# A change to a kernel

A Trainium2 kernel in raw Bass. Each change is traced through the code before it is run; then its result is given, and at the end why.

## The inputs

From the reference program:

~~~python
D_MODEL = 2048
BATCH = 1
SEQ = 256
DEPTH = 1
DEC_BATCH = 8
DEC_SEQ = 1
PAST_LEN = 2048
PAGE_SIZE = 128
HEAD_DIM = 128
H_DN = 8
H_MOBA = 8
W_DN = H_DN * HEAD_DIM
W_MOBA = H_MOBA * HEAD_DIM
W_MIX = W_DN + W_MOBA
CONV_W = 4
CONV_CH = 3 * W_DN
DN_CHUNK = 64
MOBA_BLOCK = 256
MOBA_TOPK = 3
MOBA_Q_CHUNK = 16
N_BUCKETS = 32
MAX_DISTANCE = 128
N_MEM = 256
H_X = 4
W_X = H_X * HEAD_DIM
D_FF = -(-(8 * D_MODEL) // (3 * 256)) * 256
ALPHA = (2 * DEPTH) ** 0.25
BETA_INIT = (8 * DEPTH) ** -0.25
LN_EPS = 1e-5
RMS_EPS = 1e-6
L2_EPS = 1e-6
OFF_ZA = 3 * W_DN
OFF_BA = 4 * W_DN
OFF_AA = OFF_BA + H_DN
OFF_QB = OFF_AA + H_DN
OFF_KB = OFF_QB + W_MOBA
OFF_VB = OFF_KB + W_MOBA
W_IN_COLS = OFF_VB + W_MOBA
kernel_name = 'hybrid_gdn_moba_decoder_step'
~~~

The reference program's inputs, by name, type and shape:

~~~text
x_prompt: float32 [1, 256, 2048]
x_sample: float32 [8, 1, 2048]
cache_k: float32 [1, 160, 128, 8, 128]
cache_v: float32 [1, 160, 128, 8, 128]
cache_mem_k: float32 [1, 8, 256, 4, 128]
cache_mem_v: float32 [1, 8, 256, 4, 128]
state_dn: float32 [1, 8, 8, 128, 128]
state_conv: float32 [1, 8, 3, 3072]
page_table: int32 [8, 16]
mem_prompt: float32 [1, 256, 2048]
w_in: float32 [1, 2048, 7184]
dn_conv_w: float32 [1, 4, 3072]
dn_a_log: float32 [1, 8]
dn_dt_bias: float32 [1, 8]
dn_norm_w: float32 [1, 128]
w_out: float32 [1, 2048, 2048]
rel_bias: float32 [32, 8]
x_wq: float32 [1, 2048, 512]
x_wkv: float32 [1, 2048, 1024]
x_wo: float32 [1, 512, 2048]
ffn_w1: float32 [1, 2048, 11264]
ffn_w2: float32 [1, 5632, 2048]
ln_g: float32 [1, 3, 2048]
ln_b: float32 [1, 3, 2048]
~~~

## The kernel

This version passes the check below. Parts that the changes do not touch are left out, as marked.

~~~python
from contextlib import ExitStack
import math
import numpy as np
import concourse.bass as bass
from concourse import mybir
F32 = mybir.dt.float32
F32R = mybir.dt.float32r
I32 = mybir.dt.int32
U32 = mybir.dt.uint32
ACT = mybir.ActivationFunctionType
ALU = mybir.AluOpType
AXX = mybir.AxisListType.X
ds = bass.ds
P = 128
D_MODEL = 2048
KC = D_MODEL // P
SEQ = 256
NSAMP = 8
T = SEQ + NSAMP
H = 8
HX = 4
N_MEM = 256
PAST = 2048
# ... lines 24 to 84 left out
    def __init__(self, sem, names, start=0):
        self.sem, self.start = sem, start
        self.n = len(names)
        self.order = {name: j + 1 for j, name in enumerate(names)}
        assert len(self.order) == self.n, names
    def at(self, name, i=0):
# ... lines 91 to 93 left out
def wait(eng, steps, name, i=0):
    eng.wait_ge(steps.sem, steps.at(name, i))
def build(nc, a, o):
    ctx = ExitStack()
    with ctx:
        def sb(name, shape, dt=F32, stack=ctx):
            return stack.enter_context(nc.sbuf_tensor(name, shape, dt))
        def sem(name):
            return ctx.enter_context(nc.semaphore(name))
# ... lines 103 to 111 left out
        xh = sb("xh", [P, KC, T], F32R)
        xl = sb("xl", [P, KC, T], F32R)
        raw = sb("raw", [P, 2, KC, P])
        wh = sb("wh", [P, 2, KC, P], F32R)
        wl = sb("wl", [P, 2, KC, P], F32R)
# ... lines 117 to 120 left out
        pj = sb("pj", [P, 32, T], stack=mix)
# ... lines 122 to 135 left out
        brow = sb("brow", [64, 130], stack=mix)
# ... lines 137 to 142 left out
        sraw = sb("sraw", [P, PAST], stack=mix)
# ... lines 144 to 146 left out
        at = 0
# ... lines 148 to 196 left out
        def span(room, at, width, rows_=P):
# ... lines 198 to 262 left out
        at = 0
# ... lines 264 to 289 left out
        psum_g = ctx.enter_context(nc.psum_tensor("psum_g", [P, 2, 512], F32))
        M = ctx.enter_context(nc.psum_tensor("M", [P, 6, 512], F32))
# ... lines 292 to 297 left out
        hi_done, raw_used, mm_done, psum_free = (sem(n) for n in ("hi_done", "raw_used", "mm_done", "psum_free"))
# ... lines 299 to 315 left out
        se_act = steps("se_act", ["rows0"])
# ... lines 317 to 333 left out
        c_pe = steps("c_pe", ["tv", "sc", "tp", "oo"])
        c_act = steps("c_act", ["tv", "e", "tp"])
        c_dve = steps("c_dve", ["big", "mx", "rc", "pr", "oo"])
        z_act, z_dve = (steps(f"z_{e}", [name]) for e, name in (("act", "z"), ("dve", "oz")))
# ... lines 338 to 352 left out
        f_act = steps("f_act", ["sq", "log", "rsq", "hi2", "hi3", "hi0", "hi1"])
        f_dve = steps("f_dve", ["ow", "oz0", "lo2", "lo3", "oz1", "lo0", "lo1"])
# ... lines 355 to 380 left out
        STAGES = {}
# ... lines 382 to 386 left out
        UNITS = 4 * (STAGES["a"][1] + STAGES["b"][1])
# ... lines 388 to 402 left out
        def steps_at(u, place):
# ... lines 404 to 414 left out
            first = {(1, 3): 7, (2, 1): 10, (2, 3): 13, (3, 1): 16}.get((r, place))
# ... lines 416 to 422 left out
        def load_unit(sp, turn, u, src, nk=KC):
            sp.wait_ge(raw_used, turn * 4 + (u + 1))
            sp.dma_start(raw[:, u % 2, 0:nk], src).then_inc(raw_full[u % 2], 16)
        def upper(act, turn, u, nk=KC):
            act.wait_ge(raw_full[u % 2], turn * 32 + 16 * (u // 2 + 1))
            act.wait_ge(mm_done, turn * 4 + (u + 1))
            nc.scalar.copy(wh[:, u % 2, 0:nk], raw[:, u % 2, 0:nk]).then_inc(hi_done, 1)
        def lower(eng, turn, u, nk=KC):
            eng.wait_ge(hi_done, turn * 4 + (u + 1))
            eng.wait_ge(raw_used, turn * 4 + (u + 2))
            eng.tensor_tensor(wl[:, u % 2, 0:nk], raw[:, u % 2, 0:nk], wh[:, u % 2, 0:nk].bitcast(F32),
                                    ALU.subtract).then_inc(raw_used, 1)
        def upper_next(act, turn, u, nk=KC):
            upper(act, turn, u + 1, nk) if u < 3 else upper(act, turn + 1, 0, nk)
        def lower_next(dve, turn, u, nk=KC):
            lower(dve, turn, u + 1, nk) if u < 3 else lower(dve, turn + 1, 0, nk)
        def products(pe, out, s, w_at, x_hi, x_lo, nk, before=lambda k: None, after=lambda k: None, done=None, order=(),
                     read=None, read_at=()):
            order = tuple(order) or tuple(range(nk))
# ... lines 442 to 453 left out
        def unit(pe, turn, u, x_hi, x_lo, width=T, nk=KC, before=lambda k: None, after=lambda k: None, order=(),
                 read=None, read_at=()):
            pe.wait_ge(raw_used, turn * 4 + (u + 3))
            pe.wait_ge(psum_free, turn * 4 + (u + 1))
            products(pe, psum_g[:, u % 2, 0:width], u % 2, lambda w, s, k: w[:, s, k],
                     x_hi, x_lo, nk, before, after, mm_done, order, read, read_at)
        def lower_half(eng, turn, u, half):
            part = slice(half * KC // 2, (half + 1) * KC // 2)
            if not half:
                eng.wait_ge(hi_done, turn * 4 + (u + 1))
                eng.wait_ge(raw_used, turn * 4 + (u + 2))
            ins = eng.tensor_tensor(wl[:, u % 2, part], raw[:, u % 2, part], wh[:, u % 2, part].bitcast(F32), ALU.subtract)
            if half:
                ins.then_inc(raw_used, 1)
        def unit_done(eng, turn, u):
            eng.wait_ge(mm_done, turn * 4 + (u + 3))
        def unit_slots(pe, turn, u, between):
            pe.wait_ge(raw_used, turn * 4 + (u + 3))
            pe.wait_ge(psum_free, turn * 4 + (u + 1))
            out = psum_g[:, u % 2, 0:T]
            for k in range(KC):
# ... lines 475 to 477 left out
                if k == KC - 1:
                    last.then_inc(mm_done, 1)
# ... lines 480 to 483 left out
        KTAIL = 56 - 24
# ... lines 485 to 489 left out
        XH, XL = (lambda k: xh[:, k]), (lambda k: xl[:, k])
# ... lines 491 to 497 left out
        def ffn_bank(u, peeled):
            return BANKS[u] if peeled else psum_g[:, u % 2]
# ... lines 500 to 504 left out
        def mix_room_free(eng):
            wait(eng, f_dve, "lo1")
# ... lines 507 to 519 left out
        def _(sp):
            per = KC // PARTS
            turn, n = STAGES["q"]
            sp.wait_ge(raw_used, 1)
            parts = [slice(per * g, per * (g + 1)) for g in range(PARTS)]
            first, second, third = (w_tile(a["w_in_t"], KTAIL + u) for u in range(3))
            for g, part in enumerate(parts):
                end = g == PARTS - 1
                sp.dma_start(x_in[:, part], a["x_t"][:, part]).then_inc(d_x[g], 16)
                sp.dma_start(raw[:, 0, part], first[:, part]).then_inc(raw_full[0] if end else d_w[g], 16)
                sp.dma_start(raw[:, 1, part], second[:, part]).then_inc(raw_full[1] if end else d_v[g], 16)
            for g, part in enumerate(parts):
# ... lines 532 to 538 left out
            for g, name in enumerate(("ln_g_t", "ln_b_t")):
# ... lines 540 to 580 left out
            def ahead(u):
                load_unit(sp, turn, u, mixer_tile(u) if u < UNITS else w_tile(a["w_out_t"], u - UNITS))
            def load_states(first, last):
                for b in range(first, last):
# ... lines 585 to 621 left out
            for u in range(4):
                sp.wait_ge(raw_used, turn * 4 + (u + 1))
                sp.dma_start(raw[:, u % 2].rearrange("p (k c) n -> p k (c n)", c=4), w_tile(a["x_wo_t"], u))\
                  .then_inc(raw_full[u % 2], 16)
            for s1_, s2_, first, nk in GROUPS:
                turn, n = STAGES[s1_]
                with sp.Fori(0, n) as i:
                    for u in range(4):
                        load_unit(sp, i + turn, u, w_tile(a["w1_t"], i * 4 + (2 * first + u)))
# ... lines 631 to 634 left out
            for g, part in enumerate(LN_PARTS):
# ... lines 636 to 644 left out
        def _(pool):
# ... lines 646 to 655 left out
            def keep_edge(i):
                pool.wait_ge(psum_free, 4 * (turn + i) + 5)
                nc.gpsimd.tensor_copy(edge[:, i:i + 17:8], pj[:, i:i + 17:8, SEQ - 3:T]).then_inc(a_pool.sem, 1)
# ... lines 659 to 700 left out
            pool.wait_ge(psum_free, 4 * turn + FIRST_Z + 2)
            wait(pool, a_pool, "edge", STAGES["a"][1] - 1)
            pool.dma_start(o["kv"][:, 8:16], kv[:, 8:16]).then_inc(e_out, 16)
# ... lines 704 to 709 stand in the diff
                wait(pool, m_act, f"h{b // 2}")
                pool.dma_start(xk[:, b], a["mem_k_t"][b]).then_inc(xk_full, 16)
            wait(pool, x_pe, "ss")
# ... lines 713 to 736 left out
        def _(act):
# ... lines 738 to 744 left out
            for g in range(PARTS):
                part = slice(per * g, per * (g + 1))
                act.wait_ge(d_x[g], 16)
                nc.scalar.copy(xh[:, part], x_in[:, part]).then_inc(s_act.sem, 1)
                act.wait_ge(d_w[g] if g < PARTS - 1 else raw_full[0], 16)
                nc.scalar.copy(wh[:, 0, part], raw[:, 0, part]).then_inc(s_act.sem, 1)
                act.wait_ge(d_v[g] if g < PARTS - 1 else raw_full[1], 16)
                nc.scalar.copy(wh[:, 1, part], raw[:, 1, part]).then_inc(s_act.sem, 1)
            act.sem_inc(hi_done, 2)
            turn, n = STAGES["q"]
            def scaled(u):
                unit_done(act, turn, u)
                nc.scalar.mul(qb[:, u], psum_g[:, u % 2, 0:T], SCALE).then_inc(psum_free, 1)
# ... lines 758 to 760 left out
            unit_done(act, turn, 0)
            for g in range(2):
                act.wait_ge(d_y[g], 16)
            nc.scalar.copy(wh[:, 0, 0:2 * per], raw[:, 0, 0:2 * per]).then_inc(s_act.sem, 1)
            act.wait_ge(d_y[2], 16)
            act.wait_ge(raw_full[0], 32)
            nc.scalar.copy(wh[:, 0, 2 * per:], raw[:, 0, 2 * per:]).then_inc(hi_done, 1)
# ... lines 768 to 801 left out
            nc.scalar.copy(brow[:], M[0:64, 0, 0:130]).then_inc(s_act.sem, 1)
# ... lines 803 to 807 left out
            def project(u):
                unit_done(act, turn, u)
# ... lines 810 to 814 left out
                acc_ = psum_g[:, u % 2]
                if u >= FIRST_Z:
                    j = u - FIRST_Z
                    if j >= 2:
                        wait(act, z_dve, "oz", j - 2)
# ... lines 820 to 826 left out
                else:
                    to = pj[:, u // 4 + 8 * (u % 4)] if u % 4 < 3 else kv[:, u // 4]
                nc.scalar.copy(to, acc_[:, 0:T]).then_inc(psum_free, 1)
            def convolved(i):
# ... lines 831 to 836 left out
                nc.scalar.activation(pj[:, i + 16, 0:SEQ], ct[:, 2, 0:SEQ], ACT.Silu).then_inc(a_act.sem, 1)
# ... lines 838 to 879 left out
            def exps(j):
                wait(act, c_dve, "mx", j)
# ... lines 882 to 896 left out
            for u in range(UNITS):
                if u == UNITS - 2:
                    wait(act, g_dve, "so")
                    nc.scalar.activation(f_tmp[:, 0], so, ACT.Square).then_inc(f_act.sem, 1)
# ... lines 901 to 913 left out
                elif 0 <= i < n and u % 4 == 2:
                    norms(i)
                if 0 <= b < NSAMP and not rows_first:
# ... lines 917 to 923 stand in the diff
                    wait(act, a_act, "silu_s", n - 1)
                    nc.scalar.activation(smp_rs, smp[:, 0:16], ACT.Square).then_inc(n_act.sem, 1)
                elif u == KEY_UNITS + 2:
# ... lines 927 to 953 left out
                if u in (UNITS - 4, UNITS - 3):
                    s = u - (UNITS - 4)
# ... lines 956 to 960 left out
                if u == UNITS - 2:
                    act.preload_act_table_set("natural_log_exp_and_others")
                    wait(act, f_pe, "rms")
                    nc.scalar.activation(f_tmp[:, 1].rearrange("p h b -> p (h b)"), M[:, 4, 256:320], ACT.Ln, bias=RMS_EPS,
                                         scale=1.0 / P).then_inc(f_act.sem, 1)
                    wait(act, f_act, "log")
                    nc.scalar.activation(f_tmp[:, 1], f_tmp[:, 1], ACT.Exp, scale=-0.5).then_inc(f_act.sem, 1)
                    act.preload_act_table(ACT.Silu)
                elif u == UNITS - 1:
                    wait(act, w_dve, "out")
                    for g in range(2):
                        wait(act, f_pe, f"read{2 + g}")
                        nc.scalar.copy(xh[:, 8 + 4 * g:12 + 4 * g], qb[:, 4 * g:4 * g + 4]).then_inc(f_act.sem, 1)
                    wait(act, z_dve, "oz", 3)
                    wait(act, f_dve, "oz0")
                    wait(act, f_pe, "read0")
                    nc.scalar.copy(xh[:, 0:4], pj[:, 0:4]).then_inc(f_act.sem, 1)
# ... lines 978 to 981 left out
                project(u)
                if r == 5:
                    second_chunk(p)
# ... lines 985 to 994 stand in the diff
                    act.wait_ge(sq_added, SUMS[i] + u)
                nc.scalar.activation(xt[:, u % 2], m, ACT.Square).then_inc(sq_made, 1)
            def layer_norm(i, before={}, after={}):
# ... lines 998 to 1002 left out
                for g, part in enumerate(LN_PARTS):
                    if g in before:
                        before[g]()
# ... lines 1006 to 1014 left out
                    nc.scalar.copy(xh[:, part], xf[:, part]).then_inc(l_act.sem, 1)
                    if g in after:
                        after[g]()
            turn, n = STAGES["out"]
            for i in range(n):
# ... lines 1020 to 1025 stand in the diff
                        act.wait_ge(d_mem, 16)
                        nc.scalar.copy(mem_h[:, part], mem_in[:, part]).then_inc(m_act.sem, 1)
                    square(0, turn, 4 * i + u, xf[:, 4 * i + u])
            def memory_keys(u):
                turn, _ = STAGES["wk"]
                unit_done(act, turn, u)
                nc.scalar.copy(mem_k[:, u], psum_g[:, u % 2, 0:N_MEM]).then_inc(psum_free, 1)
            turn, _ = STAGES["wk"]
            upper_next(act, turn, 0)
            layer_norm(0, before={0: lambda: (memory_keys(0), upper_next(act, turn, 1))},
# ... lines 1036 to 1039 left out
            for u in range(4):
                if u:
                    upper_next(act, turn, u)
                unit_done(act, turn, u)
                nc.scalar.mul(xq[:, u], psum_g[:, u % 2, 0:T], SCALE).then_inc(psum_free, 1)
# ... lines 1045 to 1061 left out
            unit_done(act, turn, 3)
            nc.scalar.copy(mem_v[:, 0], psum_g[:, 0]).then_inc(x_act.sem, 1)
# ... lines 1064 to 1066 left out
            nc.scalar.copy(xh[:, 0:4, 0:SEQ], M[:, 0:2].rearrange("p b (h n) -> p (b h) n", h=2)).then_inc(x_act.sem, 1)
# ... lines 1068 to 1071 left out
            nc.scalar.copy(xh[:, 0:4, SEQ:T].rearrange("p h (b g) -> p h b g", g=4),
# ... lines 1073 to 1097 left out
            def weight_sums(turn, u, pair, peeled):
                unit_done(act, turn, u)
# ... lines 1100 to 1102 left out
            def gate(slot, unit_, pair, first):
                act.wait_ge(fx_done, unit_ + 1)
                if not first:
# ... lines 1106 to 1125 left out
            for s1_, s2_, first, nk in GROUPS:
                if s1_ != "w1a":
                    turn, n = STAGES[s1_]
                    with act.Fori(0, n) as i:
                        for u in range(4):
                            upper_next(act, i + turn, u)
                            if u % 2 == 0:
                                unit_done(act, i + turn, u)
                                act.wait_ge(psum_free, i * 4 + (4 * turn + u + 2))
                                nc.scalar.activation(sg[:], psum_g[:, 0, 0:T], ACT.Silu).then_inc(psum_free, 1)
                turn, n = STAGES[s2_]
                last = s2_ == "w2c"
                if not last:
                    with act.Fori(0, n) as i:
                        for u in range(4):
                            upper_next(act, i + turn, u)
                            if s2_ == "w2a":
# ... lines 1143 to 1147 left out
                                nc.scalar.copy(xh[:, ds(i * 4 + u, 1)].rearrange("p a n -> p (a n)"), m).then_inc(up_done, 1)
# ... lines 1149 to 1163 left out
        def _(dve):
            dve.sem_inc(raw_used, 2)
# ... lines 1166 to 1168 left out
            for g in range(PARTS):
                part = slice(per * g, per * (g + 1))
                wait(dve, s_act, f"hx{g}")
                nc.vector.tensor_tensor(xl[:, part], x_in[:, part], xh[:, part].bitcast(F32),
                                        ALU.subtract).then_inc(s_dve.sem, 1)
                wait(dve, s_act, f"hw{g}")
                nc.vector.tensor_tensor(wl[:, 0, part], raw[:, 0, part], wh[:, 0, part].bitcast(F32),
                                        ALU.subtract).then_inc(s_dve.sem, 1)
                wait(dve, s_act, f"hv{g}")
                nc.vector.tensor_tensor(wl[:, 1, part], raw[:, 1, part], wh[:, 1, part].bitcast(F32),
                                        ALU.subtract).then_inc(s_dve.sem, 1)
            wait(dve, s_dve, f"lv{PARTS - 1}")
            dve.sem_inc(raw_used, 2)
            turn, n = STAGES["q"]
            wait(dve, s_act, "h2")
            nc.vector.tensor_tensor(wl[:, 0, 0:2 * per], raw[:, 0, 0:2 * per], wh[:, 0, 0:2 * per].bitcast(F32),
                                    ALU.subtract).then_inc(s_dve.sem, 1)
            dve.wait_ge(hi_done, 3)
            nc.vector.tensor_tensor(wl[:, 0, 2 * per:], raw[:, 0, 2 * per:], wh[:, 0, 2 * per:].bitcast(F32),
                                    ALU.subtract).then_inc(raw_used, 1)
# ... lines 1189 to 1194 left out
            lower_next(dve, turn, 2)
# ... lines 1196 to 1206 left out
            lower_next(dve, turn, 3)
# ... lines 1208 to 1218 left out
            lower_next(dve, turn + 1, 0)
# ... lines 1220 to 1224 left out
            lower_next(dve, turn + 1, 1)
            lower_next(dve, turn + 1, 2)
            lower_next(dve, turn + 1, 3)
# ... lines 1228 to 1244 left out
            head = lambda s, i: pj[:, i + 8 * s]
# ... lines 1246 to 1266 left out
            def delta(p, s):
# ... lines 1268 to 1276 left out
                def quarter(x, q, to=None):
                    to = q if to is None else to
# ... lines 1279 to 1288 left out
                elif s == 1:
                    wait(dve, b_act, "egb", p)
                    vec(nc.vector.tensor_tensor(qd, pj[:, 2 * p:2 * p + 2, P:SEQ], egb, ALU.mult))
# ... lines 1292 to 1369 left out
                elif s == 28:
                    wait(dve, b_act, "rsq", p)
                    vec(nc.vector.scalar_tensor_tensor(pj[:, 2 * p:2 * p + 2, 0:SEQ], oc.rearrange("p (h c) n -> p h (c n)", c=2),
                                                       norm_w[:, 0:1], t1.rearrange("p (h c) n -> p h (c n)", c=2), ALU.mult,
# ... lines 1374 to 1380 stand in the diff
                wait(dve, se_dve, "rows1")
                nc.vector.tensor_reduce(gate, sraw[0:64].rearrange("p (n t) -> p n t", n=BLOCKS), AXX, ALU.add).then_inc(se_dve.sem, 1)
                wait(dve, se_dve, "gate")
# ... lines 1384 to 1412 left out
                nc.vector.tensor_tensor(smp[:, 8:16], smp[:, 8:16], smp_rs[:, 8:16], ALU.mult).then_inc(n_dve.sem, 1)
            def own_products():
                dve.wait_ge(psum_free, 4 * turn + KEY_UNITS + 2)
# ... lines 1416 to 1428 stand in the diff
                        dst = by_turn[:, :, 32 * j:32 * (j + 1)]
                        if n_ == 0:
                            ins = nc.vector.tensor_scalar(dst, block_n, picked[:, j, 0:1], None, ALU.mult)
                        else:
                            ins = nc.vector.scalar_tensor_tensor(dst, block_n, picked[:, j, n_:n_ + 1], dst, ALU.mult, ALU.add)
                    ins.then_inc(e_dve.sem, 1)
            def largest():
                wait(dve, e_pe, "own")
                nc.vector.scalar_tensor_tensor(probs[:, 768:769], M[0:64, 0, 448:449], brow[:, 128:129], brow[:, 129:130],
# ... lines 1438 to 1453 left out
            def scores_max(j):
# ... lines 1455 to 1460 left out
                last.then_inc(c_dve.sem, 1)
                wait(dve, c_dve, "big", j)
                nc.vector.tensor_scalar(astat[:, 0], astat[:, 0], -1.0, None, ALU.mult).then_inc(c_dve.sem, 1)
            def scores_norm(j):
                wait(dve, c_act, "e", j)
                nc.vector.reciprocal(astat[:, 2], astat[:, 1]).then_inc(c_dve.sem, 1)
                wait(dve, c_dve, "rc", j)
                nc.vector.tensor_scalar(att_p[:, 0:P], att_p[:, 0:P], astat[:, 2, 0:1], None, ALU.mult)
                nc.vector.tensor_scalar(att_p[:, P:3 * P], att_p[:, P:3 * P], astat[:, 2, 1:2], None, ALU.mult).then_inc(c_dve.sem, 1)
            def head_out(j):
                wait(dve, c_pe, "oo", j)
                nc.vector.tensor_copy(qb[:, j, 0:SEQ], M[:, D_, 256:512]).then_inc(c_dve.sem, 1)
            def gated(j):
                wait(dve, z_act, "z", j)
                wait(dve, b_dve, "ow", j // 2)
                nc.vector.tensor_tensor(pj[:, j, 0:SEQ], pj[:, j, 0:SEQ], zt[:, j % 2], ALU.mult).then_inc(z_dve.sem, 1)
# ... lines 1477 to 1508 left out
            def sample_gate(half):
                part = slice(4 * half, 4 * half + 4)
                wait(dve, f_dve, "ow")
                wait(dve, z_act, "z", 4 * half + 3)
                nc.vector.tensor_tensor(pj[:, part, SEQ:T], so[:, part], zs[:, part], ALU.mult).then_inc(f_dve.sem, 1)
# ... lines 1514 to 1518 left out
            for u in range(UNITS):
# ... lines 1520 to 1529 left out
                elif u == UNITS - 2:
                    sample_out()
                elif u == UNITS - 1:
                    wait(dve, f_act, "rsq")
                    nc.vector.scalar_tensor_tensor(so, so, norm_w[:, 0:1], f_tmp[:, 1], ALU.mult, ALU.mult).then_inc(f_dve.sem, 1)
                    sample_gate(0)
                inverting = p >= 0 and 1 <= r <= 4
                if inverting:
                    lower_half(dve, turn, u + 1, 0)
                if 1 <= j - 1 < H:
                    head_out(j - 1)
                step(1)
                if u == KEY_UNITS:
                    score_rows()
                if inverting:
                    lower_half(dve, turn, u + 1, 1)
                else:
                    lower(dve, turn, u + 1)
                if j == 1:
                    head_out(0)
                if u == KEY_UNITS + 3:
                    scores_max(0)
                    spread()
                step(2)
                i, c = divmod(u, 4)
                if u == KEY_UNITS + 2:
                    normalise(n - 1)
# ... lines 1557 to 1586 left out
                elif u == UNITS - 4:
                    sample_rows(0)
                elif u == UNITS - 3:
# ... lines 1590 to 1598 left out
            for g in (2, 3, 0, 1):
# ... lines 1600 to 1602 left out
                wait(dve, f_act, f"hi{g}")
                src = pj[:, 4 * g:4 * g + 4] if g < 2 else qb[:, 4 * g - 8:4 * g - 4]
                nc.vector.tensor_tensor(xl[:, 4 * g:4 * g + 4], src, xh[:, 4 * g:4 * g + 4].bitcast(F32),
                                        ALU.subtract).then_inc(f_dve.sem, 1)
# ... lines 1607 to 1620 left out
            def layer_norm(i, between={}):
# ... lines 1622 to 1642 left out
                def low(g):
                    part = LN_PARTS[g]
                    wait(dve, l_act, f"h{g}", ROUND[i])
                    nc.vector.tensor_tensor(xl[:, part], xf[:, part], xh[:, part].bitcast(F32),
# ... lines 1647 to 1668 left out
                    low(4)
                    low(5)
                else:
# ... lines 1672 to 1683 stand in the diff
                if u == 0:
                    dve.wait_ge(d_resid, 16)
                nc.vector.scalar_tensor_tensor(m, m, ALPHA, psum_g[:, u % 2, 0:T], ALU.mult, ALU.add).then_inc(psum_free, 1)
                if u < 4 * n - 1:
# ... lines 1688 to 1694 left out
            layer_norm(0, {"msq": lambda: lower_next(dve, turn, 0), "n1": lambda: lower_next(dve, turn, 1),
                           "n2": lambda: lower_next(dve, turn, 2), "n3": lambda: lower_next(dve, turn, 3),
                           "n5": lambda: lower_next(dve, STAGES["xq"][0], 0)})
            turn, n = STAGES["xq"]
            for u in range(1, 4):
                lower_next(dve, turn, u)
# ... lines 1701 to 1708 left out
            lower_next(dve, turn, 0)
# ... lines 1710 to 1724 left out
            lower_next(dve, turn, 1)
# ... lines 1726 to 1735 left out
            lower_next(dve, turn, 2)
            lower_next(dve, turn, 3)
            unit_done(dve, turn, 3)
            nc.vector.tensor_copy(mem_v[:, 1], psum_g[:, 1]).then_inc(x_dve.sem, 1)
# ... lines 1740 to 1742 left out
            nc.vector.tensor_tensor(xl[:, 0:4, 0:SEQ], M[:, 0:2].rearrange("p b (h n) -> p (b h) n", h=2),
                                    xh[:, 0:4, 0:SEQ].bitcast(F32), ALU.subtract).then_inc(x_dve.sem, 1)
# ... lines 1745 to 1748 left out
            nc.vector.tensor_tensor(xl[:, 0:4, SEQ:T].rearrange("p h (b g) -> p h b g", g=4),
                                    M[:, 5, 256:288].rearrange("p (g b h) -> p h b g", g=4, b=2),
                                    xh[:, 0:4, SEQ:T].bitcast(F32).rearrange("p h (b g) -> p h b g", g=4),
# ... lines 1752 to 1764 left out
            for u in range(3):
                lower_next(dve, turn, u)
                if u:
                    raw_lower(range(4 * u - 4, 4 * u), f"h{u - 1}")
                unit_done(dve, turn, u)
                for at_, banks in (((4 * u, M[:, 0:4, 0:T]),) if u % 2 == 0 else
                                   ((4 * u, M[:, 4:6, 0:T]), (4 * u + 2, psum_g[:, :, 0:T]))):
# ... lines 1772 to 1774 left out
            lower_next(dve, turn, 3)
# ... lines 1776 to 1779 left out
            unit_done(dve, turn, 3)
            nc.vector.scalar_tensor_tensor(xf[:, 14:16], xf[:, 14:16], ALPHA, psum_g[:, :, 0:T], ALU.mult,
# ... lines 1782 to 1784 left out
            lower_next(dve, turn, 0)
# ... lines 1786 to 1821 left out
            lower_next(dve, turn, 1)
            other_sums(("s1", "s2", "s3", "s4"), xf, fsum[:])
            lower_next(dve, turn, 2)
# ... lines 1825 to 1827 left out
            lower_next(dve, turn, 3)
# ... lines 1829 to 1837 left out
            lower_next(dve, turn + 1, 0)
            wait(dve, r_act, "rstd")
            for u in range(RAW_UNITS):
                if u == 6:
                    evict(turn, u, u, u // 2, True)
                    lower_next(dve, turn + 1, 3)
                    continue
                if u == 3 or u == 5:
                    evict(turn, u, u, u // 2, True)
                    lower_next(dve, turn + 1, u // 2)
# ... lines 1848 to 1851 left out
            with dve.Fori(RAW_UNITS // 4, n) as i:
                for u in range(4):
                    lower_next(dve, i + turn, u)
# ... lines 1855 to 1857 left out
            def gate_unit(turn, u, at, first, half, j):
                unit_done(dve, turn, u)
                dve.wait_ge(psum_free, at + (u + 2))
                dve.wait_ge(gl_done, j + (first + 1))
                nc.vector.tensor_tensor(gu[:, half], sg[:], psum_g[:, 1, 0:T], ALU.mult).then_inc(psum_free, 1)
# ... lines 1863 to 1865 left out
                dve.wait_ge(gh_done, j + (first + 1))
# ... lines 1867 to 1871 left out
            for s1_, s2_, first, nk in GROUPS:
                turn, n = STAGES[s1_]
                if s1_ == "w1b":
                    with dve.Fori(0, n // 2) as i:
                        for s in range(2):
                            for u in range(4):
                                lower_next(dve, i * 2 + (turn + s), u)
                                if u % 2:
                                    gate_unit(i * 2 + (turn + s), u, i * 8 + 4 * (turn + s), first, u // 2, i * 4 + (2 * s + u // 2))
# ... lines 1881 to 1889 left out
                elif s1_ == "w1c":
                    with dve.Fori(0, n) as i:
                        for u in range(4):
                            lower_next(dve, i + turn, u)
                            if u % 2:
                                gate_unit(i + turn, u, i * 4 + 4 * turn, first, u // 2, i * 2 + u // 2)
# ... lines 1896 to 1899 left out
                def onto_residual(i, u, m, nk_next, squared=-1, chunk=None):
                    if nk_next:
                        lower_next(dve, i + turn, u, nk_next)
                    if squared >= 0:
                        add_square(2, squared)
                    if s2_ == "w2a":
                        dve.wait_ge(up_done, i * 4 + (u + 1))
                        nc.vector.tensor_tensor(xl[:, chunk].rearrange("p a n -> p (a n)"), m,
                                                xh[:, chunk].bitcast(F32).rearrange("p a n -> p (a n)"), ALU.subtract).then_inc(low_done, 1)
                        dve.wait_ge(low_done, i * 4 + (u + 1))
                    unit_done(dve, i + turn, u)
                    nc.vector.scalar_tensor_tensor(m, m, ALPHA if s2_ == "w2a" else 1.0, psum_g[:, u % 2, 0:T], ALU.mult,
# ... lines 1912 to 1928 left out
        def _(pe):
            pe.sem_inc(mm_done, 2)
# ... lines 1931 to 1941 left out
            for g in range(PARTS):
                for s in range(2):
                    wait(pe, s_dve, f"l{'wv'[s]}{g}")
                    for k in range(per * g, per * (g + 1)):
                        out, end = psum_g[:, s, 0:T], k == KC - 1
                        nc.tensor.matmul(out, wh[:, s, k], xh[:, k], start=(k == 0), stop=False)
                        nc.tensor.matmul(out, wh[:, s, k], xl[:, k], start=False, stop=False)
                        last = nc.tensor.matmul(out, wl[:, s, k], xh[:, k], start=False, stop=end)
                        if end:
                            last.then_inc(mm_done, 1)
# ... lines 1952 to 1957 left out
            products(pe, psum_g[:, 0, 0:T], 0, lambda w, s, k: w[:, s, k], XH, XL, KC,
                     before=lambda k: pe.wait_ge(raw_used, 5) if k == 2 * per else None, done=mm_done)
# ... lines 1960 to 1964 left out
            unit(pe, turn, 3, XH, XL)
            unit(pe, turn + 1, 0, XH, XL)
# ... lines 1967 to 1973 left out
            unit(pe, turn + 1, 1, XH, XL)
# ... lines 1975 to 1978 left out
            unit(pe, turn + 1, 2, XH, XL)
            unit(pe, turn + 1, 3, XH, XL)
            turn, n = STAGES["a"]
            def score(i, u, heads=range(H)):
# ... lines 1983 to 1988 left out
                for h in heads:
                    for p, m in enumerate(pages):
# ... lines 1991 to 2000 left out
            def delta(p, s):
# ... lines 2002 to 2014 left out
                def own(kind, w):
                    return pj[:, 8 * kind + 2 * p + w // 2, (w % 2) * P:(w % 2 + 1) * P]
# ... lines 2017 to 2095 left out
                elif s == 27:
                    wait(pe, b_act, "sq", p)
                    nc.tensor.matmul(M[:, C_], ones, flat4(at0), start=True, stop=True).then_inc(b_pe.sem, 1)
            def value_turn(j):
# ... lines 2100 to 2107 stand in the diff
            def head_scores(j):
                if j == 0:
                    wait(pe, n_act, "log")
                for t in range(2):
# ... lines 2112 to 2114 left out
            def head_turn(j):
                wait(pe, c_dve, "pr", j)
                for w in range(3):
                    last = nc.tensor.transpose(M[:, 1, w * P:(w + 1) * P], att_p[:, w * P:(w + 1) * P], ident)
# ... lines 2119 to 2124 stand in the diff
            def page_values(group, between=lambda: None):
                if group == 0:
                    pe.wait_ge(v_weights, 1)
                    wait(pe, e_act, "pt")
# ... lines 2129 to 2155 left out
            def beside(u, k):
# ... lines 2157 to 2165 left out
                if k == 1:
                    if u == KEY_UNITS + 1:
                        wait(pe, se_act, "rows0")
# ... lines 2169 to 2178 left out
                elif k == 5:
# ... lines 2180 to 2183 left out
                    elif u == UNITS - 2:
                        wait(pe, f_act, "sq")
                        nc.tensor.matmul(M[:, 4, 256:320], ones, f_tmp[:, 0].rearrange("p h b -> p (h b)"), start=True,
                                         stop=True).then_inc(f_pe.sem, 1)
                elif k == 7:
# ... lines 2189 to 2198 left out
                    first, *rest = tiles_at(u, 1) or (None,)
                    if first:
                        delta(p, first)
# ... lines 2202 to 2205 left out
                elif k == 9:
# ... lines 2207 to 2213 left out
                    elif u == UNITS - 3:
# ... lines 2215 to 2231 left out
            def behind(u):
                p, r = pair_at(u)
                first, *rest = tiles_at(u, 3) or (None,)
                if first:
                    delta(p, first)
# ... lines 2237 to 2241 left out
                if u in (UNITS - 5, UNITS - 4):
                    state_rows(u - (UNITS - 5))
# ... lines 2244 to 2247 left out
            mixed = tuple(range(8, KC)) + tuple(range(8))
            for u in range(UNITS):
# ... lines 2250 to 2252 left out
                if u == UNITS - 1:
                    unit(pe, turn, u, XH, XL, after=lambda k: beside(u, k), order=mixed, read=f_pe.sem, read_at=(11, 15, 3))
                else:
                    unit(pe, turn, u, XH, XL, after=lambda k: beside(u, k))
                behind(u)
            def gathered(i, sums, squares):
                pe.wait_ge(sum_done, SUMS[i + 1])
                for j, x in enumerate(sums):
                    nc.tensor.matmul(M[:, 0, 0:T], ones, x, start=(j == 0), stop=False)
                pe.wait_ge(sq_added, SUMS[i + 1])
                for j, x in enumerate(squares):
                    nc.tensor.matmul(M[:, 1, 0:T], ones, x, start=(j == 0), stop=False)
            def last_sum(i, turn, units, x_last):
                pe.wait_ge(psum_free, 4 * turn + units + 2)
                for x in x_last:
                    last = nc.tensor.matmul(M[:, 0, 0:T], ones, x, start=False, stop=(x is x_last[-1]))
                last.then_inc(l_pe.sem, 1)
            def last_square(i, sq_last):
                pe.wait_ge(sq_made, SQUARES[i + 1])
                for x in sq_last:
                    last = nc.tensor.matmul(M[:, 1, 0:T], ones, x, start=False, stop=(x is sq_last[-1]))
                last.then_inc(l_pe.sem, 1)
# ... lines 2275 to 2283 stand in the diff
            gathered(0, [acc[:]], [acc2[:]])
            turn_out, (turn, n) = turn, STAGES["wk"]
            wait(pe, m_dve, f"l{PARTS - 1}")
# ... lines 2287 to 2292 left out
            for u in range(4):
                unit(pe, turn, u, MH, ML, width=N_MEM, after=statistics if u == 0 else lambda k: None)
            turn, n = STAGES["xq"]
            for u in range(4):
                unit(pe, turn, u, XH, XL, before=normed(0) if u == 0 else lambda k: None)
# ... lines 2298 to 2315 left out
            def memory_values(u):
                pe.wait_ge(raw_used, turn * 4 + (u + 3))
                w_at = lambda w, k: w[:, u % 2].rearrange("p (k c) n -> p k (c n)", c=4)[:, k]
                for k in range(4):
                    for w, m in ((wh, mem_h), (wh, mem_l), (wl, mem_h)):
                        for t in range(2):
                            last = nc.tensor.matmul(psum_g[:, t], m[:, 4 * u + k, t * P:(t + 1) * P], w_at(w, k),
                                                    start=(u == 0 and k == 0 and w is wh and m is mem_h),
                                                    stop=(u == 3 and k == 3 and w is wl), skip_group_check=True)
                last.then_inc(mm_done, 1)
# ... lines 2326 to 2367 left out
            for u in range(4):
                pe.wait_ge(raw_used, turn * 4 + (u + 3))
                pe.wait_ge(psum_free, turn * 4 + (u + 1))
                for c in range(4):
                    bank_ = M[:, c, 0:T] if u % 2 == 0 else M[:, 4 + c, 0:T] if c < 2 else psum_g[:, c - 2, 0:T]
                    last = products(pe, bank_, u % 2, lambda w, s_, k: w[:, s_, 4 * k + c], XH, XL, 4)
                    if u == 3 and c == 1:
                        last.then_inc(x_pe.sem, 1)
                last.then_inc(mm_done, 1)
# ... lines 2377 to 2383 left out
            for u in range(RAW_UNITS):
                pe.wait_ge(raw_used, turn * 4 + (u + 3))
# ... lines 2386 to 2389 left out
                products(pe, ffn_bank(u, True)[:, 0:T + 2], u % 2, lambda w, s, k: w[:, s, k], RH, RL, KC,
                         before=raw_ready if u == 0 else lambda k: None, done=mm_done)
# ... lines 2392 to 2397 left out
            for s1_, s2_, first, nk in GROUPS:
# ... lines 2399 to 2402 left out
                with pe.Fori(RAW_UNITS // 4 if raw_ else 0, n) as i:
                    for u in range(4):
                        unit(pe, i + turn, u, RH if raw_ else XH, RL if raw_ else XL, width=T + 2 if raw_ else T)
                turn, n = STAGES[s2_]
                def gated_up_to(k):
                    if k in (0, nk - 1):
                        pe.wait_ge(gl_done, first + nk + 1 + (k == nk - 1))
                GH, GL = (lambda k: gh[:, k]), (lambda k: gl[:, k])
                for u in range(4):
                    unit(pe, turn, u, GH, GL, nk=nk, before=gated_up_to if u == 0 else lambda k: None)
                with pe.Fori(1, n) as i:
                    for u in range(4):
                        unit(pe, i + turn, u, GH, GL, nk=nk)
# ... lines 2416 to 2428 left out
def laid_out(inputs):
# ... lines 2430 to 2445 left out
    for n, first, nk in (("a", 0, 16), ("b", 16, 16), ("c", 32, 12)):
        a["w2%s_t" % n] = np.ascontiguousarray(w2[:, :, first:first + nk])
# ... lines 2448 to 2477 left out
~~~

## The check

Each version is built for the chip and then run in the instruction-level simulator with its race detector on. The run must end, and the outputs must be finite and agree with the reference within bounds. A version can fail by a data race, a semaphore race, a deadlock, NaN or inf, wrong values, a read of memory that it has not written, or a refusal by the build. The simulator fills memory that was never written with NaN and refuses most reads of bytes that still belong to an earlier tile.

## Change 1, to the kernel above

~~~diff
--- before.py
+++ after.py
@@ -704,6 +704,7 @@
             pool.dma_start(o["edge"], edge[:]).then_inc(e_out, 16)
             pool.dma_start(o["conv_kept"], a["state_conv"][0, :, 1:3]).then_inc(conv_kept, 16)
             mix_room_free(pool)
+            pool.wait_ge(psum_free, 4 * STAGES["out"][0] + 3 + 3)
             pool.dma_start(mem_in[:], a["mem_t"]).then_inc(d_mem, 16)
             nc.gpsimd.memset(xqz, 0.0).then_inc(x_pool.sem, 1)
             for b in range(NSAMP):
@@ -917,7 +918,8 @@
                     page_rows(b)
                 if u == KEY_UNITS:
                     act.wait_ge(k_used, K_RING + NSAMP * PAGES)
-                    nc.scalar.copy(sraw[0:64, 0:1024].rearrange("p (g n) -> p g n", g=2), M[0:64, 0:2]).then_inc(se_act.sem, 1)
+                    nc.scalar.copy(sraw[0:64, 0:1024].rearrange("p (n e m) -> p n m e", n=4, e=8),
+                                   M[0:64, 0:2].rearrange("p g (b m e) -> p (g b) m e", b=2, e=8)).then_inc(se_act.sem, 1)
                     load_slope(0)
                     load_slope(1)
                 elif u == KEY_UNITS + 1:
@@ -985,10 +987,6 @@
                 if u == KEY_UNITS + 2:
                     wait(act, e_dve, "max")
                     nc.scalar.activation(probs, probs, ACT.Exp, bias=pstat[:, 0:1], accum_out=pstat[:, 1:2]).then_inc(e_act.sem, 1)
-            unit_done(act, turn, UNITS - 1)
-            wait(act, z_dve, "oz", H - 1)
-            wait(act, f_dve, "oz1")
-            nc.scalar.copy(xh[:, 4:8], pj[:, 4:8]).then_inc(f_act.sem, 1)
             def square(i, turn, u, m):
                 act.wait_ge(psum_free, 4 * turn + u + 3)
                 if u >= 2:
@@ -1020,6 +1018,10 @@
                 for u in range(4):
                     upper_next(act, turn + i, u)
                     if i == 0 and u == 0:
+                        unit_done(act, STAGES["a"][0], UNITS - 1)
+                        wait(act, z_dve, "oz", H - 1)
+                        wait(act, f_dve, "oz1")
+                        nc.scalar.copy(xh[:, 4:8], pj[:, 4:8]).then_inc(f_act.sem, 1)
                         act.preload_act_table_set("natural_log_exp_and_others")
                     if i == 2:
                         part = slice(per * u, per * (u + 1))
@@ -1374,7 +1376,8 @@
                                                        ALU.mult))
             def score_rows():
                 dve.wait_ge(k_used, K_RING + NSAMP * PAGES)
-                nc.vector.tensor_copy(sraw[0:64, 1024:2048].rearrange("p (g n) -> p g n", g=2), M[64:128, 0:2])\
+                nc.vector.tensor_copy(sraw[0:64, 1024:2048].rearrange("p (n e m) -> p n m e", n=4, e=8),
+                                      M[64:128, 0:2].rearrange("p g (b m e) -> p (g b) m e", b=2, e=8))\
                   .then_inc(se_dve.sem, 1)
             def pick_blocks():
                 wait(dve, se_act, "rows0")
@@ -1416,13 +1419,14 @@
                 nc.vector.tensor_tensor(prod.rearrange("p b h -> p h b"), qb[:, :, SEQ:T], kv[:, 0:8, SEQ:T],
                                         ALU.mult).then_inc(e_dve.sem, 1)
             def last_page():
-                nc.vector.scalar_tensor_tensor(sraw[0:64, 15 * P:], sraw[0:64, 15 * P:], brow[:, 128:129], brow[:, 0:P],
+                page = sraw[0:64, 14 * P:].rearrange("p (e m) -> p e m", e=8)[:, :, 16:32]
+                nc.vector.scalar_tensor_tensor(page, page, brow[:, 128:129], brow[:, 0:P].rearrange("p (m e) -> p e m", e=8),
                                                ALU.subtract, ALU.add).then_inc(e_dve.sem, 1)
                 wait(dve, e_dve, "last")
             by_turn = probs[:, 0:256 * TOPK].rearrange("p (e m) -> p e m", e=8)
             def gather_blocks(first, last):
                 for n_ in range(first, last):
-                    block_n = sraw[0:64, 256 * n_:256 * (n_ + 1)].rearrange("p (n e) -> p e n", e=8)
+                    block_n = sraw[0:64, 256 * n_:256 * (n_ + 1)].rearrange("p (e m) -> p e m", e=8)
                     if n_:
                         wait(dve, e_dve, f"c{n_ - 1}")
                     for j in range(TOPK):
@@ -1672,12 +1676,14 @@
                     for g in range(2, NG):
                         centre(g)
                         scale(g)
+            turn, n = STAGES["out"]
+            lower_next(dve, turn, 0)
             wait(dve, f_dve, "lo1")
             clear_acc(0)
-            turn, n = STAGES["out"]
             for u in range(4 * n):
                 m = xf[:, u]
-                lower_next(dve, turn + u // 4, u % 4)
+                if u:
+                    lower_next(dve, turn + u // 4, u % 4)
                 if u:
                     add_square(0, u - 1)
                 unit_done(dve, turn, u)
@@ -2100,8 +2106,6 @@
                 pe.wait_ge(psum_free, 4 * turn + KEY_UNITS + j + 3)
                 if j == 0:
                     wait(pe, a_act, "log", 7)
-                else:
-                    wait(pe, c_dve, "oo", j - 1)
                 for t in range(2):
                     last = nc.tensor.transpose(M[:, D_, t * P:(t + 1) * P], kv[:, H + j, t * P:(t + 1) * P], ident)
                 last.then_inc(c_pe.sem, 1)
@@ -2119,6 +2123,8 @@
                 last.then_inc(c_pe.sem, 1)
             def head_values(j):
                 wait(pe, c_act, "tp", j)
+                if j:
+                    wait(pe, c_dve, "oo", j - 1)
                 nc.tensor.matmul(M[:, D_, 256:256 + P], vk_rows[:, 0], att_pt[:, 0], start=True, stop=True)
                 nc.tensor.matmul(M[:, D_, 256 + P:512], vk_rows[:, 0], att_pt[:, 1], start=True, stop=False)
                 nc.tensor.matmul(M[:, D_, 256 + P:512], vk_rows[:, 1], att_pt[:, 2], start=False, stop=True).then_inc(c_pe.sem, 1)
@@ -2275,9 +2281,25 @@
             def normed(i):
                 return lambda k: [wait(pe, l_lo, f"lo{g}", i) for g in range(NG) if LN_PARTS[g].start == k]
             turn, n = STAGES["out"]
-            for u in range(4):
-                unit(pe, turn, u, XH, XL, order=mixed,
-                     before=lambda k: wait(pe, f_dve, f"lo{k // 4}") if u == 0 and k % 4 == 0 else None)
+            def out_first():
+                first = STAGES["out"][0]
+                out = psum_g[:, 0, 0:T]
+                pe.wait_ge(hi_done, first * 4 + 1)
+                pe.wait_ge(psum_free, first * 4 + 1)
+                for at, (w, x, g) in enumerate(((wh, xh, 2), (wh, xh, 3), (wh, xl, 2), (wl, xh, 2), (wl, xh, 3), (wh, xl, 3),
+                                                (wh, xh, 0), (wl, xh, 0), (wh, xl, 0), (wh, xh, 1), (wl, xh, 1), (wh, xl, 1))):
+                    if at == 3:
+                        pe.wait_ge(raw_used, first * 4 + 3)
+                    if x is xh and w is wh:
+                        wait(pe, f_act, f"hi{g}")
+                    elif x is xl:
+                        wait(pe, f_dve, f"lo{g}")
+                    for k in range(4 * g, 4 * g + 4):
+                        last = nc.tensor.matmul(out, w[:, 0, k], x[:, k], start=(at == 0 and k == 8), stop=(at == 11 and k == 7))
+                last.then_inc(mm_done, 1)
+            out_first()
+            for u in range(1, 4):
+                unit(pe, turn, u, XH, XL, order=mixed)
             with pe.Fori(1, n) as i:
                 for u in range(4):
                     unit(pe, i + turn, u, XH, XL)
~~~

### Trace

1. Hunks in order.
 - Pool waits for `psum_free` before the `mem_in` DMA.
 - ACT `rows0` copy: `M[0:64,0:2]` goes to `sraw[0:64,0:1024]`, permuted within each block.
 - ACT `hi1` copy of `xh[:,4:8]` leaves the end of the mixer.
 - It returns behind the first `upper_next` of "out".
 - DVE `score_rows`: the same permutation for `M[64:128,0:2]`.
 - `last_page` and `gather_blocks` read `sraw` in the new order.
 - DVE `lower_next(turn,0)` of "out" comes before `clear_acc(0)`.
 - `value_turn` loses its wait on `oo` j-1, in bank `D_`.
 - `head_values` gains that wait.
 - PE: `out_first` replaces unit 0 of "out", in `psum_g` bank 0.

2. Pool wait. PE unit v (v = 4*turn+u) needs `psum_free >= v+1`, and `square` takes v+3 as "unit v evicted". So `4*out+3+3` means out unit 3 is evicted. ACT first needs `d_mem` at i = 2. By then it has squared units 0 to 7 and produced upper halves through unit 8, so DVE can evict units 0 to 3 without `mem_in`. No cycle appears. `mix_room_free` still guards the bytes.

3. Is the `sraw` layout consistent? Output `(n e m)`: 1024/(4*8) gives m = 32, strides 256, 1, 32. Input `(b m e)`: 512/(2*8) = 32, and `(g b)` merges with strides 512 and 256. Both sides are [64,4,32,8]. Element t = 8m+e of block n lands at 256n+32e+m. For n=0, t=0 this is 0; for n=3, t=255 it is 768+224+31 = 1023. DVE fills 1024 to 2047 alike. Three free dimensions are encodable, and the PSUM operands are fp32 reads.

4. Readers. `gather_blocks` takes `(e m) -> e m` as [64,8,32], matching `dst`, and element (e,m) is the old one. `last_page`: `14*P` = 1792 is block 7, and m from 16 to 31 means t from 128 to 255. `brow` index 8(m-16)+e has the same shape [64,8,16]. The `gate` reduction sums all 256 elements of a block, so the permutation changes rounding order only. All printed readers agree.

5. Could moving `hi1` lock ACT? `upper(out,1)` waits for `mm_done >= 4*out+2`, the same count as `unit_done(a,UNITS-1)`. It also needs `raw_full[1]`, whose load needs `raw_used >= 4*out+2`. `lower(4*out-1)` gives that at DVE iteration UNITS-2. SP's order around that load is left out, though `ahead` does accept `u - UNITS`. The `f_act` order sq, log, rsq, hi2, hi3, hi0, hi1 is kept. The `xh[:,4:8]` write still follows the last mixer unit.

6. DVE's early `lower_next(turn,0)` is `lower(out,1)`, needing `hi_done >= 4*out+2` and `raw_used >= 4*out+3`. The loop at UNITS-1 has lowered out unit 0, giving 4*out+3. ACT reaches `upper(out,1)` without needing this lower. The later `if u:` prevents a second one. `clear_acc` remains behind `lo1`.

7. `out_first`. `hi_done >= 4*out+1` covers `wh[:,0]`, and `psum_free >= 4*out+1` covers bank 0. Group 2 uses entries 0, 2, 3; group 3 uses 1, 4, 5; group 0 uses 6, 7, 8; group 1 uses 9, 10, 11. That is 12 passes of 4, or 48 matmuls, each of the three products once per k. The first has k = 8 with start, the last k = 7 with stop. Entry 3 waits `raw_used >= 4*out+3` before the first `wl`; later `wl` entries stand after it. Each `xl` entry waits its `lo`, and each `xh` group has been waited for through `hi`. `mm_done` rises once, to 4*out+3. The sums are complete.

8. Now bank `D_`. `value_turn(j)` writes `M[:, D_, 0:256]` on PE. `head_out(j-1)` reads `M[:, D_, 256:512]` on DVE and increments `oo` j-1. The columns differ, but both cover all partitions of one bank. The PSUM page of the Trainium skill says that two engines in the same bank and quadrant collide even at disjoint columns, and that nothing in hardware arbitrates.

9. Does something else order this pair? `c_pe` counts tv, sc, tp, oo per head, so PE issues `head_values(j-1)`, then `value_turn(j)`. DVE's read becomes possible at completion of `head_values(j-1)`. `value_turn(j)` itself waits for `psum_free >= 4*turn+KEY_UNITS+j+3`, meaning the value projection of head j was evicted by ACT's `project`. Printed `project` waits on `unit_done` and, for late units, `oz`; it names no `oo`. For j = 1 the count is KEY_UNITS+4, the eviction of unit KEY_UNITS+1.

10. Do the DVE counts supply the order? `c_dve` counts big, mx, rc, pr, oo per head, so mx or pr of head j implies `oo` j-1. Those waits sit in `exps(j)`, `head_turn(j)` and thus `head_values(j)`, all behind `value_turn(j)`. The moved wait in `head_values` is consequently already implied by pr j and tp j, and restores nothing for the transposes.

11. Can `raw_used` close it? For head 0, DVE performs `lower_half(dve, turn, u + 1, 1)` and only afterwards `if j == 1: head_out(0)`. `raw_used` thus does not hold PE's unit u+1 behind `head_out(0)`. For later heads `head_out(j-1)` precedes that lower, but this protects only a `value_turn` in a later PE unit. The exact slot in `beside` and any delta step ahead of it are left out. No printed line orders the pair for head 0, nor for a later head in the same unit.

12. Another pair in `D_`: ACT's tv copy of 0:256 for head j-1 precedes tp j-1 in `c_act`, which `head_values(j-1)` waits for. That one closes. DVE's read against PE's transposes stays open.

13. Weighing: the layout, `out_first` and the semaphore counts hold as printed. The removed `oo` wait was the printed order between PE writes and a DVE read in one PSUM bank. The forecast is a bank conflict on `M[:, D_]` between `value_turn(j)` and `head_out(j-1)`. The doubt is a hidden delta wait that happens to order them, or a checker that compares columns only.

Verdict before the run: it fails with a data race (chance of passing: 39 in 100).

### Result

The version failed with a data race.

~~~text
PsumBankConflict: PSUM bank conflict (core 0): DVE READ(M) and the earlier PE WRITE(M) both use PSUM bank 7, partitions 0-31, and nothing orders them: the earlier instruction is PE instruction #3862 and engine DVE is only synchronized with PE instructions through #3854.
Prior Instruction I-11104 :  PE Matmult out=[dt.float32@M_set+2688:[[3072, 128], [1, 128]]] in=[dt.float32@C_set:[[2078, 128], [1, 128]], dt.float32@kv_set+2504:[[4224, 128], [1, 128]]] start_tensor_calc=True stop_tensor_calc=True is_transpose=True tile_size=(128, 128) tile_position=(0, 0)  update:S[c_pe]++1
Current Instruction I-5225 : DVE TensorCopy wait:S[c_pe]>=4 out=[dt.float32@qb_set:[[2112, 128], [1, 256]]] in=[dt.float32@M_set+2816:[[3072, 128], [1, 256]]]  update:S[c_dve]++1
~~~

## Trying a fix

Steps 8, 9 and 11 found it. PE #3862 (I-11104) is `value_turn(1)`'s last transpose; DVE's I-5225 is `head_out(0)`, released by `c_pe` >= 4 and synchronized only through #3854. The deleted `oo` wait must precede the transposes again; its `head_values` copy is redundant.

~~~diff
--- before.py
+++ after.py
@@ -2107,4 +2107,6 @@
                 if j == 0:
                     wait(pe, a_act, "log", 7)
+                else:
+                    wait(pe, c_dve, "oo", j - 1)
                 for t in range(2):
                     last = nc.tensor.transpose(M[:, D_, t * P:(t + 1) * P], kv[:, H + j, t * P:(t + 1) * P], ident)
@@ -2124,6 +2126,4 @@
             def head_values(j):
                 wait(pe, c_act, "tp", j)
-                if j:
-                    wait(pe, c_dve, "oo", j - 1)
                 nc.tensor.matmul(M[:, D_, 256:256 + P], vk_rows[:, 0], att_pt[:, 0], start=True, stop=True)
                 nc.tensor.matmul(M[:, D_, 256 + P:512], vk_rows[:, 0], att_pt[:, 1], start=True, stop=False)
~~~

PE now issues `value_turn(j)` only after `head_out(j - 1)` has read bank `D_`, for every head, as in the version that passed. No count changes, and that wait was already satisfiable there, so it brings no new cycle. The remaining risk is a second fault in the parts that run later: ACT's `upper_next` now stands before `hi1`, and SP's order around that load is left out. The other moved waits recount correctly, so passing is likely. Chance of passing: 86 in 100.

The patched version passed the check.

The run confirms the restored order between `head_out(j - 1)` and `value_turn(j)`; no fault in the later parts showed, though the patched version was not run on a chip. The patch cures the fault. It takes back the moved `oo` wait and gives up the overlap of those transposes with DVE's read; all other hunks stay. Deleting the `head_values` wait was not run alone, but step 10 shows it redundant.

## Why change 1 failed

By the PSUM page of the Trainium skill, a PE write and a DVE read must be ordered per bank and quadrant, not per address. Before the change, the `else:` wait in `value_turn` gave that order for every head after the first; in `head_values` it stood behind the transposes.

On a chip, an overlap raises `PSUM_COLLISION` and can spoil the read, according to the same page. How often the two would overlap is not run.

The trace in hindsight. The trace's forecast was right, and steps 8 to 11 decided it.

Step 2 is false in "produced upper halves through unit 8". At i = 2, u = 0, `upper_next` stands before the `d_mem` wait and makes unit 9 first. The conclusion survives, since unit 3 can still be evicted without `mem_in`.

Both doubts of step 13 are settled: no hidden delta wait ordered this pair, and the checker compares banks rather than columns. SP's load order, which step 5 left unseen, did not lock the patched version. The slot in `beside` from step 11 stays unseen, but the restored wait orders the pair wherever that slot lies.

To carry over. When a cross-engine wait is moved later past a PSUM access, check every access it now no longer precedes for a shared bank and quadrant with the other engine's accesses, reads and writes alike, even where the columns are disjoint, unless something else orders the two.
